# A change to a kernel

A Trainium2 kernel in Tile. Each change is traced through the code before it is run; then its result is given, and at the end why.

## The inputs

From the reference program:

~~~python
D_MODEL = 1024
BATCH = 1
SEQ = 512
DEPTH = 2
DA_HEADS = 8
DA_HEAD_DIM = 64
DA_WIDTH = DA_HEADS * 2 * DA_HEAD_DIM
SSD_WIDTH = D_MODEL
SSD_HEAD_DIM = 64
SSD_HEADS = SSD_WIDTH // SSD_HEAD_DIM
SSD_GROUPS = 2
SSD_STATE = 128
SSD_CONV = 4
SSD_CHUNK = 128
SSD_CONV_DIM = SSD_WIDTH + 2 * SSD_GROUPS * SSD_STATE
SW_HEADS = 16
SW_KV_HEADS = 2
SW_GQ = SW_HEADS // SW_KV_HEADS
SW_HEAD_DIM = 64
SW_WIDTH = SW_HEADS * SW_HEAD_DIM
SW_KV_WIDTH = SW_KV_HEADS * SW_HEAD_DIM
WINDOW = 128
Q_BLOCK = 128
EPS = 1e-5
N_EVEN = (DEPTH + 1) // 2
N_ODD = DEPTH // 2
EVEN_IN = 4 * DA_WIDTH + SSD_WIDTH + SSD_CONV_DIM + SSD_HEADS
EVEN_SPLITS = [DA_WIDTH, 2 * DA_WIDTH, 3 * DA_WIDTH, 4 * DA_WIDTH,
               4 * DA_WIDTH + SSD_WIDTH, 4 * DA_WIDTH + SSD_WIDTH + SSD_CONV_DIM]
ODD_IN = 2 * SW_WIDTH + 2 * SW_KV_WIDTH
ODD_SPLITS = [SW_WIDTH, SW_WIDTH + SW_KV_WIDTH, SW_WIDTH + 2 * SW_KV_WIDTH]
DEPTH_2 = 1
HEAD_DIM = 64
SB_HEADS = 4
DSA_HEADS = 4
NSA_HEADS = 4
def setup_inputs(seed=0):
    out = dict(first_inputs(seed))
    for name, value in second_inputs(seed + 1).items():
        if name != "x":
            out[name + "_2"] = value
    return out
def setup_inputs(seed=0):
    import zlib
    import numpy as np
    out = dict(_drawn_inputs(seed))
    spreads = {}
    factors = {'conv_b_a': 2.788,
     'ssd_norm_a': 3.955,
     'lambda_q1_a': 8.0,
     'lambda_k1_a': 8.0,
     'lambda_k2_a': 2.8,
     'subln_a': 6.812,
     'norm_c': 7.126,
     'b_in_c': 4.336,
     'cmp_pos_k_2': 8.0,
     'cmp_pos_v_2': 3.475,
     'norm_mem_q_2': 8.0,
     'norm_mem_kv_2': 6.816,
     'sinks_c': 4.913,
     'norm_ffn_2': 8.0}
    for name, (base, spread) in spreads.items():
        noise = np.random.default_rng([zlib.crc32(name.encode()), seed]).standard_normal(out[name].shape)
        drawn = base * np.exp(spread * noise) if base else spread * noise
        out[name] = __import__('jax').numpy.asarray(drawn.astype(out[name].dtype))
    for name, factor in factors.items():
        out[name] = (out[name] * factor).astype(out[name].dtype)
    return out
~~~

## The kernel

This version passes the check below. Parts that the changes do not touch are left out, as marked.

~~~python
import functools
import math
from contextlib import ExitStack
import numpy as np
import concourse.bass as bass
from concourse import mybir
F32 = mybir.dt.float32
F32R = mybir.dt.float32r
AF = mybir.ActivationFunctionType
OP = mybir.AluOpType
AX = mybir.AxisListType
S = 512
P = 128
# ... lines 14 to 16 left out
EPS6 = 1e-6
LOWEST = float(np.finfo(np.float32).min)
SLOPE_A = [2.0 ** -(h + 1) for h in range(8)]
SLOPE_C = [2.0 ** (-0.5 * (h + 1)) for h in range(16)]
# ... lines 21 to 48 stand in the diff
    n = w.shape[1] // P
    u = np.zeros((n, P, 8, P), np.float32)
    u[:, :, :kt] = w.reshape(kt, P, n, P).transpose(2, 1, 0, 3)
    return u
# ... lines 53 to 57 left out
def weight_units(a):
    d = {}
    wa = a["w_in_a"][0]
    for key, off, n in (("q", 0, 8), ("k", 1024, 8), ("v", 2048, 8), ("g", 3072, 8), ("z", 4096, 8), ("xbc", 5120, 12)):
        for j, u in enumerate(_units(wa[:, off:off + n * P], 8)):
            d[key, j] = u
# ... lines 64 to 69 left out
    for key, off, n in (("cq", 0, 8), ("ck", 1024, 1), ("cv", 1152, 1), ("cg", 1280, 8)):
        for j, u in enumerate(_units(wc[:, off:off + n * P], 8)):
            d[key, j] = u
# ... lines 73 to 85 left out
    for name, parts in (("kbi", ("k_b", "k_idx")), ("ksw", ("k_sel", "k_win")), ("kvc", ("k_cmp", "v_cmp")),
                        ("vbs", ("v_b", "v_sel"))):
        d[name, 0] = _units(np.concatenate([c[p] for p in parts], 1), 8)[0]
# ... lines 89 to 103 left out
    for key, off in (("fa", 0), ("fb", FF * P)):
        for j, u in enumerate(_units(wf[:, off:off + FF * P], 8)):
            d[key, j] = u
# ... lines 107 to 146 left out
NCOLS = sum(n for _, n in COLS)
def const_tables():
# ... lines 149 to 153 left out
    small = [
        ("ident", np.eye(P)),
# ... lines 156 to 163 left out
    small = np.concatenate([np.asarray(v, f) for _, v in small], 1)
    d = p + 384 - np.arange(S)[None, :]
    inv = np.power(f(10000.0), -np.arange(0, 64, 2, dtype=f) / f(64)).astype(f)
    ang = np.arange(S, dtype=f)[None, :] * inv[:, None]
# ... lines 168 to 172 left out
SMALL = [("ident", P), ("tri", P), ("lmin", P), ("masked", P), ("strict", P), ("dsamin", P), ("tc", 256),
         ("cmp", P)]
NSMALL = sum(n for _, n in SMALL)
BIGS = {"ta": 0, "tm": 1, "cos": 2, "sin": 3}
def pack(a, order):
    units = weight_units(a)
    assert sorted(map(str, units)) == sorted(map(str, order))
    w = np.stack([units[k] for k in order])
    cols = np.concatenate([np.asarray(v, np.float32) for _, v in data_cols(a)], 1)
    small, big = const_tables()
    w2 = lambda w: np.concatenate([w, w], 1)
    return {
# ... lines 185 to 188 left out
        "xt": np.ascontiguousarray(a["x"][0].T).reshape(8, P, S),
# ... lines 190 to 195 left out
NUNITS = 53 + 16 + 18 + 8 + 17 + 24 + 6 + 8 + 2 + 4 + 2 + 44 + 24
SHAPES = {"w": (NUNITS, P, 8, P), "cols": (P, NCOLS), "small": (P, NSMALL), "big": (4, P, S), "xt": (8, P, S),
          "memt": (8, P, 256), "cw1k": (P, 16, P), "cw1v": (P, 16, P), "cw2k": (P, P), "cw2v": (P, 64)}
class Lane:
    def __init__(self, b, engine, name):
        self.b, self.engine, self.name = b, engine, name
    def __getattr__(self, op):
        f = getattr(self.engine, op)
        def call(out, *args, **kw):
            aps = [a for a in (*args, *kw.values()) if isinstance(a, bass.AP)]
            outs = [out]
            if op == "tensor_tensor_reduce":
# ... lines 208 to 242 stand in the diff
        self.lead, self.leading, self.xkey, self.since = 0, [], None, 0
        pool = lambda name, bufs, **kw: ctx.enter_context(tc.tile_pool(name=name, bufs=bufs, **kw))
        self.cp = pool("consts", 1)
        self.wrp = pool("wraw", 3)
        self.wsp = pool("wsplit", WSPLIT)
        self.tp = pool("t", NT)
        self.sp = pool("small", 4)
        self.dram = pool("park", 1, space=bass.MemoryType.DRAM)
        self.ps = pool("psum", 2, space=bass.MemoryType.PSUM)
# ... lines 252 to 264 left out
        self.ident = self.cst["ident"]
        self.mhalf = self.cp.tile([P, 8], F32, name="mhalf")
        nc.gpsimd.memset(self.mhalf, -0.5)
        nc.scalar.activation(self.cp.tile([P, 8], F32, name="first"), self.mhalf, AF.Exp)
        self.ones = {}
        for n in (1, 128, 512, 1024):
# ... lines 271 to 345 stand in the diff
            if got is None:
                a[0], a[2] = None, 0.0
                return True
            if got[0] == "done":
                self.done.add(got[1])
            elif got[0] == "on":
                a[2] = self.when(*got[1:]) - SLACK
            elif got[0] == "at":
                a[2] = got[1]
            elif got[0] == "need":
                a[0], a[2] = got[1], 0.0
        return False
    def take(self):
        self.o_free -= 1
        if not self.o_free:
            self.done.discard("o")
# ... lines 362 to 375 stand in the diff
                self.active.append(e)
                self.step(e)
    def force(self):
        moved = False
        for a in list(self.active):
            moved |= self.step(a)
        for e in list(self.queue):
            if moved and sum(a[3] for a in self.active if a[0] in self.done) >= self.conc:
                break
            if self.ready(e):
                self.queue.remove(e)
                self.active.append(e)
# ... lines 388 to 394 stand in the diff
                self.now = min(t)
                return True
            return any(a[0] in self.done for a in self.active + self.queue) and bool(t)
        return moved
    def wait(self, key):
        while key not in self.done:
            assert self.force(), (key, self.active, self.queue)
    def drain(self):
        while self.active or self.queue:
            assert self.force(), (self.active, self.queue)
    def tasks(self, tasks):
        pend = []
        def finish():
            for key, g in pend:
                for _ in g:
                    pass
                self.done.add(key)
            pend.clear()
        for key, after, fn in tasks:
# ... lines 414 to 418 left out
            if len(pend) == PSUM_BUFS["mm"] + (EXTRA if self.xkey not in self.done else 0):
                self.wait(self.xkey)
                finish()
            g = fn()
            next(g)
            pend.append((key, g))
            if not self.leading and self.xkey in self.done:
                finish()
        self.flush()
        self.wait(self.xkey)
        finish()
    def t(self, name, dtype=F32):
        return self.tp.tile([P, S], dtype, name=name, tag="t")
# ... lines 432 to 442 stand in the diff
        return t
# ... lines 444 to 465 stand in the diff
            self.convert()
        self.order.append(key)
        hi, lo = self.ready_units.pop(0)
        while len(self.ready_units) < AHEAD and len(self.order) + len(self.ready_units) < NUNITS:
            self.convert()
        while len(self.raws) < FETCH and len(self.order) + len(self.ready_units) + len(self.raws) < NUNITS:
            self.fetch()
        return hi, lo
    def k3(self, p, hi, lo, x, k, sl, last, n):
        mm = self.T.matmul
        xh, xl = x[k]
        mm(p[:, :n], hi[:, sl], xh[:, :n], start=k == 0, stop=False)
        mm(p[:, :n], hi[:, sl], xl[:, :n], start=False, stop=False)
        mm(p[:, :n], lo[:, sl], xh[:, :n], start=False, stop=k == last)
    def mms(self, p, hi, lo, x, slots, n=S):
# ... lines 481 to 487 stand in the diff
        p = self.p("x" if PSUM_BUFS["mm"] < k <= PSUM_BUFS["mm"] + EXTRA else "mm")
        if self.lead:
            self.lead -= 1
            self.leading.append((p, hi, lo))
# ... lines 492 to 494 left out
        else:
            self.mms(p, hi, lo, x, range(len(x)), n)
        return p
    def flush(self):
        if self.leading:
# ... lines 500 to 506 stand in the diff
        hi = self.t(name + "h", F32R)
        self.A.copy(hi[:, :n], src)
        lo = self.t(name + "l", F32R)
        self.V.tensor_sub(lo[:, :n], src, hi[:, :n].bitcast(F32))
        return hi, lo
    def stack(self, t, name):
        V, A = self.V, self.A
        u, d = self.t(name + "u", F32R), self.t(name + "d", F32R)
        top, low = slice(0, 64), slice(64, P)
        A.copy(u[top], t[top])
        A.copy(d[low], t[low])
# ... lines 518 to 523 left out
    def scaled_split(self, h, w, n=S):
        nc = self.nc
        hi = self.t("xh", F32R)
        self.A.activation(hi[:, :n], h[:, :n], AF.Copy, scale=w)
        lo = self.t("xl", F32R)
        self.V.scalar_tensor_tensor(lo[:, :n], h[:, :n], w, hi[:, :n].bitcast(F32), op0=OP.mult, op1=OP.subtract)
        return hi, lo
    def addsq(self, acc, src, n=S, scale=1.0, eng=None, last=False):
        nc = self.nc
        sq = self.t("sq")
        self.A.activation(sq[:, :n], src, AF.Square, scale=scale)
        if acc is None:
# ... lines 536 to 538 left out
        (eng or self.G).tensor_add(acc[:, :n], acc[:, :n], sq[:, :n])
        return acc
    def mean(self, acc, width, n=S):
        p = self.p("x")
        acc = acc if isinstance(acc, tuple) else (acc,)
# ... lines 544 to 548 left out
    def rstd(self, acc, width, eps, n=S):
# ... lines 550 to 553 left out
        self.G.tensor_tensor(r, v, self.mhalf[:, :nb], op=OP.pow)
        return r
    def spread(self, r, n=S, name="rstd"):
        nb = n // P
        p = self.p("x")
        for b in range(nb):
            self.T.transpose(p[:, b * P:(b + 1) * P], r[:, b:b + 1].to_broadcast([P, P]), self.ident)
        t = self.t(name)
        self.A.copy(t[:, :n], p[:, :n])
        return t
    def norm(self, acc, eps, box, key):
# ... lines 565 to 568 left out
        box.append(self.spread(c))
        yield "done", key
        yield
    def transposes(self, src, blocks=4):
        p = self.p("x")
        for b in range(blocks):
            self.T.transpose(p[:, b * P:(b + 1) * P], src[:, b * P:(b + 1) * P], self.ident)
        return p
# ... lines 577 to 595 stand in the diff
        for j in prev:
            x.append(self.scaled_split(h[j], w[:, j:j + 1]))
            acc = self.addsq(acc, h[j], last=j == 7)
        box = []
        self.xkey, self.since = key, len(self.order)
        self.lead = LEAD if x0 else LEAD_A
        self.start_now(self.norm(acc, eps, box, key))
        return x, box
    def phase_a(self, h, prev):
        nc, mm = self.nc, self.T.matmul
# ... lines 606 to 612 stand in the diff
        V.tensor_scalar_mul(hcb, col["conv_b"], 0.5)
        lamt, lam2, lamv, w08 = one("lamt", 128), one("lam2", 2), one("lamv", 2), one("w08", 1)
        V.tensor_mul(lamt, col["lam"][:, :128], col["lam"][:, 128:])
        V.tensor_reduce(lam2, lamt.rearrange("p (a b) -> p a b", a=2), axis=AX.X, op=OP.add)
        A.activation(lam2, lam2, AF.Exp)
        lambda_init = 0.8 - 0.6 * math.exp(0.0)
# ... lines 619 to 622 left out
        def silu_half(half, name):
            th = self.t(name)
            A.activation(th, half, AF.Tanh)
            V.scalar_tensor_tensor(th, th, 1.0, half, op0=OP.add, op1=OP.mult)
# ... lines 627 to 629 left out
        raw, ab, u, w, w2, dt, dA, cs, dec, cd = (one(n) for n in
                                                  ("dtraw", "dtab", "dtu", "dtw", "dtw2", "dt", "dA", "cs", "dec", "cd"))
        dt4, dec4, cd4 = d3(dt), d3(dec), d3(cd)
        D = {}
        def conv_task(j, name):
# ... lines 635 to 638 left out
            A.activation(y, xp, AF.Identity, scale=hcw[:, 4 * j + 3:4 * j + 4], bias=hcb[:, j:j + 1])
            for tap in (2, 1, 0):
                d = 3 - tap
                V.scalar_tensor_tensor(y[:, d:], xp[:, :S - d], hcw[:, 4 * j + tap:4 * j + tap + 1], y[:, d:],
                                       op0=OP.mult, op1=OP.add)
            D[name] = silu_half(y, name[0])
        def half_task(key, name):
            p = self.proj(key, x)
# ... lines 647 to 655 left out
        def dt_gen():
            dtT = D.pop("dtT")
            yield "on", dtT
            p = self.p("x")
            for c in range(4):
                self.T.transpose(p[:, c * 32:(c + 1) * 32], dtT[:32, c * P:(c + 1) * P], self.ident[:32, :32])
            V.tensor_add(d3(raw), p[:, :P].rearrange("p (c h) -> p c h", c=4)[:, :, :16],
                         col["dt_bias"][:, None, :].to_broadcast([P, 4, 16]))
            V.scalar_tensor_tensor(ab, raw, -1.0, raw, op0=OP.mult, op1=OP.min)
            A.activation(u, ab, AF.Exp)
            V.tensor_scalar_add(w, u, 2.0)
            V.reciprocal(w, w)
# ... lines 668 to 736 left out
                    V.tensor_mul(r3(pv), r3(D["prev", g, c]), cd4[:, c, 8 * g:8 * g + 8, None].to_broadcast([P, 8, 64]))
# ... lines 738 to 881 left out
        def head_end(h_):
            yield "need", ("pv", h_, 3)
            for n in "qk":
                D.pop((n, h_))
            D.pop(("vn", h_))
            po = D.pop(("o", h_))
            sq, o = self.t("sq"), self.t("at")
            A.activation(sq, po, AF.Square)
            A.copy(o, po)
# ... lines 891 to 897 left out
            V.scalar_tensor_tensor(o, o, w08, D.pop(("g", h_)), op0=OP.mult, op1=OP.mult)
            yield
            yield "need", ("q", 7)
            D["ya", h_] = self.split(o, "ya")
        P_ = functools.partial
        tasks = [("dt", None, dt_task)]
        self.add(dt_gen(), "dt")
        for g in range(2):
# ... lines 906 to 908 left out
            for J in range(4 * g, 4 * g + 4):
                tasks.append((("xs", J), None, P_(conv_task, J, ("xs", J))))
                self.add(xs_gen(J), ("xs", J))
            self.add(states(g), ("xs", 4 * g + 3))
            for J in range(4 * g, 4 * g + 4):
                tasks.append((("z", J), None, P_(half_task, ("z", J), ("z", J))))
# ... lines 915 to 924 left out
        for j in range(8):
            h[j] = self.t("h")
            self.dma(h[j], self.aps["xt"][j])
        self.wait(("gn", 1))
        ybs = [D.pop(("yb", J)) for J in range(8)]
# ... lines 930 to 933 left out
        yas = [D.pop(("ya", h_)) for h_ in range(8)]
# ... lines 935 to 937 left out
            yield j
    def phase_c(self, h, prev):
        nc, mm = self.nc, self.T.matmul
# ... lines 941 to 947 stand in the diff
        V.tensor_mul(sks, col["sinks"], col["islope_c"])
        D = {}
        def out(p, scale, bias, name):
            t = self.t(name)
            V.tensor_mul(t, p, rb[0])
            A.activation(t, t, AF.Identity, scale=scale, bias=bias)
            return t
        def k_task():
# ... lines 956 to 958 left out
            kd = [self.t("kd") for _ in range(2)]
            for kv in range(2):
                r = slice(64 * kv, 64 * kv + 64)
                self.dma(kd[kv][:64], k[r])
                self.dma(kd[kv][64:], k[r])
            self.start_now(k_gen(kd))
        def k_gen(kd):
            for kv in range(2):
                yield "on", kd[kv]
                D["k", kv] = self.split(kd[kv], "kd")
# ... lines 969 to 973 left out
        def v_gen():
            yield "on", D["vt"]
            D["v"] = self.t("v")
            A.copy(D["v"], self.transposes(D.pop("vt")))
# ... lines 978 to 991 left out
        def chain(j, i0):
# ... lines 993 to 999 left out
            for hh in range(2):
                hd = 2 * j + hh
                one = slice(hd, hd + 1)
# ... lines 1003 to 1005 left out
                for c, (i, o, w) in enumerate(segs):
                    k0 = (i + 1) * P - w
                    self.logits(p[:, c * 256:(c + 1) * 256], q[hh], D["k", kv], slice(i * P, (i + 1) * P), slice(k0, k0 + 256))
# ... lines 1009 to 1012 left out
                for c, (i, o, w) in enumerate(segs):
                    A.activation(L[:, o:o + w], L[:, o:o + w], AF.Exp, scale=SLOPE_C[hd], bias=nm[:, c:c + 1],
                                 accum_out=sm[:, c:c + 1])
# ... lines 1016 to 1071 left out
    def mem_prepare(self, after):
        nc = self.nc
        V, A = self.V, self.A
# ... lines 1075 to 1078 left out
        def prepare():
# ... lines 1080 to 1084 left out
            for k in range(0, 8, 2):
                m, hi, lo = mem[k // 2], self.t("mxh", F32R), self.t("mxl", F32R)
# ... lines 1087 to 1099 left out
            self.membox.append(self.spread(c, 256))
# ... lines 1101 to 1103 left out
    def mem_tasks(self):
        nc = self.nc
        V, A = self.V, self.A
        def v_gen(j, t):
            yield "on", t
            p = self.transposes(t, 2)
            A.copy(self.mv[:, :, j * P:(j + 1) * P], p[:, :256].rearrange("p (b c) -> p b c", b=2))
# ... lines 1111 to 1120 left out
        return [(("mkv", j), "norm_mem", functools.partial(task, j)) for j in range(4)]
    def phase_b(self, h, prev):
        nc, mm = self.nc, self.T.matmul
        col, cst = self.col, self.cst
        V, A, G = self.V, self.A, self.G
# ... lines 1126 to 1128 left out
        for j in prev:
            x.append(self.scaled_split(h[j], wm[:, j:j + 1]))
            a1 = self.addsq(a1, h[j], last=j == 7)
            a2 = self.addsq(a2, h[j], scale=col["final"][:, j:j + 1], last=j == 7)
        rb = []
        def norm2():
# ... lines 1135 to 1140 left out
            G.tensor_tensor(c, v, self.mhalf, op=OP.pow)
# ... lines 1142 to 1144 left out
            rb.append(self.spread(c2))
# ... lines 1146 to 1150 left out
            for j in range(8):
                V.scalar_tensor_tensor(h[j], h[j], col["final"][:, j:j + 1], r1, op0=OP.mult, op1=OP.mult)
                self.dma(park[j], h[j])
                h[j] = None
                yield
# ... lines 1156 to 1162 stand in the diff
        def evac(p, scale, name):
            t = self.t(name)
            if scale is None:
                V.tensor_mul(t, p, rb[0])
            else:
                V.scalar_tensor_tensor(t, p, scale, rb[0], op0=OP.mult, op1=OP.mult)
            return t
        def plain(name, key, scale=None, stacked=None):
            p = self.proj(key, x)
            yield
            T[name] = evac(p, scale, "pl")
            if stacked:
                T[stacked] = self.stack(T.pop(name), "qs")
        def twice(name, key):
            p = self.proj(key, x)
            yield
            for hh, r in enumerate(halves):
                d = T[name, hh] = self.t("kd")
                V.tensor_mul(d[r], p[r], rb[0][r])
                self.dma(d[halves[1 - hh]], d[r])
            self.start_now(twice_gen(name))
        def twice_gen(name):
            for hh in range(2):
                yield "on", T[name, hh]
                T[name, hh] = self.split(T[name, hh], "kd")
            yield "done", name
        def rope(name, key, scale=None, rows=P, post=None, stacked=None):
            p = self.proj(key, x)
            yield
            t, u = evac(p, scale, "rp"), self.t("rpu")
            for b in range(0, rows, 64):
                self.dma(u[b:b + 32], t[b + 32:b + 64])
                self.dma(u[b + 32:b + 64], t[b:b + 32])
            self.start_now(rope_gen(name, t, u, rows, post, stacked))
        def rope_gen(name, t, u, rows, post, stacked):
            yield "on", u
            G.tensor_mul(t[:rows], t[:rows], cos[:rows])
# ... lines 1200 to 1204 left out
            for half, n in enumerate(post or ()):
                d = T[n] = self.t(n)
                r = slice(64 * half, 64 * half + 64)
                self.dma(d[:64], t[r])
                self.dma(d[64:], t[r])
            for n in post or ():
                yield "on", T[n]
                T[n] = self.split(T[n], n)
# ... lines 1213 to 1215 left out
        def tok(src, name):
            yield "on", T[src]
            T[name] = self.t("tok")
            A.copy(T[name], self.transposes(T[src]))
# ... lines 1220 to 1285 left out
        bias = {0: tm[:, 384:]}
# ... lines 1287 to 1383 left out
        def compress():
            yield "need", ("r", "kvc")
            kvc = T["kvc"]
            for b in range(2):
# ... lines 1388 to 1392 left out
                src = bass.AP(tensor=st.tensor, offset=st.offset, ap=[st.ap[0], [2, 16], [16, 31]])
# ... lines 1394 to 1500 left out
        def up_task(b, u):
# ... lines 1502 to 1504 left out
            hi, lo = self.unit(("up", b, u))
# ... lines 1506 to 1519 left out
        for w in MAIN_B.split():
            k = int(w[-1]) if w[-1].isdigit() else 0
            n = w.rstrip("0123")
            half = range(4) if n[-1] == "a" else range(4, 8)
            if n == "st":
                task(plain, ("qa", k), ("q_a", k), 0.125, stacked=("qas", k))
                tasks.append((("ka", k), None, P_(twice, ("kas", k), ("k_a", k))))
                task(plain, ("va", k), ("v_a", k))
            elif n == "kbi":
                task(rope, "kbi", ("kbi", 0), post=("kb", "ki"))
            elif n == "qi":
                task(rope, ("qi", k), ("q_idx", k), stacked=("qi", k))
            elif n == "vwg":
                task(plain, "vwgt", ("vwg", 0))
            elif n == "qb":
                task(rope, ("qb", k), ("q_b", k), 0.125, stacked=("qb", k))
            elif n == "vbs":
                task(plain, "vbs", ("vbs", 0))
            elif n == "kvc":
                task(rope, "kvc", ("kvc", 0), None, 64)
            elif n == "qc":
                task(rope, ("qc", k), ("q_c", k), 0.125, stacked=("qcs", k))
            elif n == "ksw":
                task(rope, "ksw", ("ksw", 0), post=("ks", "kw"))
            elif n in ("ga", "gb"):
                for j in half:
                    tasks.append((("gm", k, j), None, P_(gm_task, k, j)))
            elif n in ("ua", "ub"):
                u = half[0] // 4
                tasks.append((("up", k, u), ("ob", k, 1), P_(up_task, k, u)))
        for w in BACK_B.split():
# ... lines 1551 to 1556 left out
            elif n == "tw":
                self.add(tok("vwgt", "vwg"), "vwgt")
            elif n == "tb":
                self.add(tok("vbs", "vbn"), "vbs")
            elif n == "se":
                self.add(select(k), "vwg")
            elif n == "dsa":
                for i in range(4):
                    self.add(dsa(k, i), ("qb", k))
            elif n == "cp":
# ... lines 1567 to 1569 left out
            elif n == "nsa":
# ... lines 1571 to 1574 left out
        self.pool_lo = False
        for j in range(8):
            h[j] = self.t("h")
            self.dma(h[j], park[j])
        y = [mg[j][1] for j in range(8)]
        for j in range(8):
            p = self.proj(("ob", j), y)
            V.scalar_tensor_tensor(h[j], p, 0.5, h[j], op0=OP.mult, op1=OP.add)
            yield j
    def phase_q(self, h, prev):
# ... lines 1585 to 1591 stand in the diff
            p = self.proj(("mq", j), x)
            yield
            D["q", j] = self.t("mq")
            V.scalar_tensor_tensor(D["q", j], p, 0.125, rb[0], op0=OP.mult, op1=OP.mult)
        def chain(j, i0):
# ... lines 1597 to 1599 left out
            for r in halves:
# ... lines 1601 to 1607 left out
                for c in range(2):
                    b = slice(c * 256, (c + 1) * 256)
                    A.activation(L[:, b], p[:, b], AF.Exp, bias=mx[:, c:c + 1], accum_out=sm[:, c:c + 1])
                V.reciprocal(sm, sm)
                for c in range(2):
                    b = slice(c * 256, (c + 1) * 256)
                    V.tensor_scalar_mul(L[:, b], L[:, b], sm[:, c:c + 1])
                es.append(L)
            yield
            pts = []
            for L in es:
                yield "on", L
                p = self.transposes(L)
                pts.append(self.t("pt"))
                A.copy(pts[-1], p)
# ... lines 1623 to 1636 left out
            if i0 == 2:
                y[j] = self.split(po, "ym")
# ... lines 1639 to 1643 left out
        self.tasks([(("mq", j), None, functools.partial(q_task, j)) for j in range(2)])
        self.drain()
        for u in range(2):
            hi, lo = self.unit(("mo", u))
            for j in range(4 * u, 4 * u + 4):
                p = self.p("mm")
                self.mms(p, hi, lo, [y[0], y[1]], [2 * (j - 4 * u), 2 * (j - 4 * u) + 1])
                V.tensor_add(h[j], p, h[j])
                yield j
    def phase_f(self, h, prev):
        nc = self.nc
        V, A, G = self.V, self.A, self.G
        x, rb = self.start(h, prev, self.col["norm_ffn"], EPS6, "norm_f")
        for part, (k0, k1) in enumerate(FF_PARTS):
# ... lines 1658 to 1666 left out
            def b_task(f):
# ... lines 1668 to 1671 left out
                a = a_.pop(f)
                G.tensor_mul(a, a, b)
                act[f] = self.split(a, "act")
            tasks = []
            for f in range(k0, k1):
                tasks += [(("fa", f), None, functools.partial(a_task, f)), (("fb", f), None, functools.partial(b_task, f))]
# ... lines 1678 to 1688 left out
        for half in range(2):
            c = slice(256 * half, 256 * half + 256)
            sums = [acc[:, c]]
            for j, (hi, lo) in zip(range(8 - HALVED, 8), units):
                p = self.p("mm")
                for k, (xh, xl) in enumerate(act):
                    self.k3(p, hi, lo, {k: (xh[:, c], xl[:, c])}, k, k, len(act) - 1, 256)
# ... lines 1696 to 1698 left out
                sums.append(sq)
            r.append(self.spread(self.rstd(tuple(sums), 1024, EPS6, 256), 256))
        for half in range(2):
            c = slice(256 * half, 256 * half + 256)
            for j in range(8):
                V.scalar_tensor_tensor(h[j][:, c], h[j][:, c], self.col["norm_fin"][:, j:j + 1], r[half][:, :256],
                                       op0=OP.mult, op1=OP.mult)
                self.dma(self.out[j][:, c], h[j][:, c])
    def run(self, stages="ACBQF"):
        nc = self.nc
        V = self.V
        h = [self.t("h") for _ in range(8)]
        self.dma(self.col["norm_a"], self.aps["cols"][:, :8])
        loads = {"x": iter(range(8))}
        for w in FIRST.split():
            if w == "x":
                j = next(loads["x"])
                self.dma(h[j], self.aps["xt"][j])
# ... lines 1717 to 1723 stand in the diff
        self.dma(self.small, self.aps["small"])
        prev = iter(range(8))
        for st in stages:
# ... lines 1727 to 1730 left out
            prev = getattr(self, "phase_" + st.lower())(h, prev)
            if st == "F":
                return
        for j in prev:
# ... lines 1735 to 1744 stand in the diff
    import concourse.tile as _tile
    from concourse.bass_utils import run_bass_kernel_spmd as _run
    a = {k: np.asarray(v) for k, v in inputs.items()}
    nc = _bacc.Bacc("TRN2", target_bir_lowering=False, num_devices=1)
    aps = {k: nc.dram_tensor(f"in_{k}_dram", s, F32, kind="ExternalInput").ap() for k, s in SHAPES.items()}
    out = nc.dram_tensor("out_0_dram", (8, P, S), F32, kind="ExternalOutput").ap()
    with _tile.TileContext(nc, schedule_with_timeline_sim=True) as tc:
        order = build(tc, aps, out)
    arrays = {f"in_{k}_dram": v for k, v in pack(a, order).items()}
    r = _run(nc, [arrays], core_ids=[0])
    o = np.asarray(r.results[0]["out_0_dram"]).reshape(1024, S)
    return np.ascontiguousarray(o.T).reshape(1, S, 1024)
~~~

## The check

Each version is built for the chip and then run in the instruction-level simulator with its race detector on. The run must end, and the outputs must be finite and agree with the reference within bounds. A version can fail by a data race, a semaphore race, a deadlock, NaN or inf, wrong values, a read of memory that it has not written, or a refusal by the build. The simulator fills memory that was never written with NaN and refuses most reads of bytes that still belong to an earlier tile. Tile gives a tile its slot at its first write; tiles of one tag take their slots in the order in which the code first writes them, while other ready work may be reordered; a deadlock over slots is found when the kernel is built.

## Change 1, to the kernel above

~~~diff
--- before.py
+++ after.py
@@ -21,28 +21,22 @@
 FF = 22
 NT = 74
 PSUM_BUFS = {"mm": 3, "x": 4, "o": 1}
-CREDIT = 8000.0
-PACE = 0.0
-PRIO = 0
-LEAD = 2
+LEAD, LEAD_A, EXTRA = 2, 3, 1
 HALVED = 3
-LEAD_A = 3
-FIRST = "x 0a x 1a x 2a x 0b 1b x x 2b x x"
-CONV = "x 0a x 1a x 2a x 0b 1b x x 2b x x"
 WSPLIT = 3
 POOL_FROM = 6
 PARK = ("va", 0)
-EXTRA = 1
-LATENCY = 400.0
-SLACK = -3000.0
-BACK = 1000.0
-AHEAD = 2
+FIRST = "x 0a x 1a x 2a x 0b 1b x x 2b x x"
+CONV = "x 0a x 1a x 2a x 0b 1b x x 2b x x"
+SLACK = 0.0
+PACE = 0.0
+AHEAD, FETCH = 2, 2
 POOL_A, POOL_B = True, True
-FETCH = 2
-MANUAL = set()
-STARTING = {mybir.EngineType.Activation, mybir.EngineType.DVE}
-RATE_A, RATE_C, RATE_B = 0.8, 0.8, 0.8
 CONC_A, CONC_C, CONC_B = 4, 4, 4
+GAP = {"V": {"V": 127, "A": 130, "G": 155, "T": 230, "D": 1350}, "A": {"V": 140, "A": 145, "G": 160, "T": 265, "D": 1350},
+       "G": {"V": 75, "A": 75, "G": 105, "T": 135, "D": 1350}, "T": {"V": 197, "A": 197, "G": 197, "T": 0, "D": 1350},
+       "D": {"V": 950, "A": 950, "G": 950, "T": 950, "D": 2300}}
+ENGINES = {mybir.EngineType.PE, mybir.EngineType.Activation, mybir.EngineType.DVE, mybir.EngineType.Pool}
 MAIN_B = "st0 st1 kbi qi0 qi1 vwg qb0 qb1 vbs ga0 gb0 ua0 ub0 kvc qc0 qc1 ksw ga1 gb1 ua1 ub1 ga2 gb2 ua2 ub2"
 BACK_B = "st0 tw se1 st1 se2 se3 tb dsa0 dsa1 cp nsa0 nsa1"
 def _units(w, kt):
@@ -208,35 +202,47 @@
                 outs.append(aps.pop())
             if "accum_out" in kw:
                 outs.append(kw["accum_out"])
-            self.b.enter(self.name, op, outs, aps)
-            return f(out, *args, **kw)
+                aps.remove(kw["accum_out"])
+            n = max(a.free_size() for a in (*outs, *aps))
+            psum = any(a.space == bass.MemoryType.PSUM for a in aps)
+            if self.name == "V":
+                fast = (op.startswith("tensor_scalar") or op == "tensor_copy") and not psum
+                ns = 69 + n * (6.25 if op == "reciprocal" else 0.521 if fast else 1.042)
+                if op in ("scalar_tensor_tensor", "tensor_tensor_scan"):
+                    ns += 61
+            elif self.name == "A":
+                ns = (51 if psum else 93) + 0.834 * n
+                ns += 94 * sum(isinstance(kw.get(a), bass.AP) for a in ("scale", "bias", "accum_out"))
+            else:
+                ns = 300 + 165 * n if kw.get("op") == OP.pow else 148 + 2.104 * n
+            self.b.enter(self.name, ns, outs, aps, functools.partial(f, out, *args, **kw))
         return call
 class Tensor:
     def __init__(self, b, engine):
         self.b, self.engine = b, engine
     def matmul(self, out, lhsT, rhs, **kw):
         n = out.free_size()
-        m = out.shape[0]
         if lhsT.dtype == F32R:
-            ns = 0.4225 * n if n >= 256 else 1.67 * n
+            ns = (n if n >= 256 else 4 * n) / 2.4 + 3
         else:
-            ns = (1.67 if m > 64 else 1.05) * n
-        self.b.enter_pe(ns, out, (lhsT, rhs))
-        return self.engine.matmul(out, lhsT, rhs, **kw)
+            ns = (4 * n if out.shape[0] > 64 else 3 * n) / 2.4
+        self.b.enter("T", max(ns, 106), [out], [lhsT, rhs], functools.partial(self.engine.matmul, out, lhsT, rhs, **kw))
     def transpose(self, out, src, ident):
-        self.b.enter_pe(0.87 * out.free_size(), out, (src,))
-        return self.engine.transpose(out, src, ident)
+        ns = 0.86 * out.free_size()
+        self.b.enter("T", ns, [out], [src], functools.partial(self.engine.transpose, out, src, ident))
 class Build:
     def __init__(self, ctx, tc, aps, out):
         self.ctx, self.tc, self.nc, self.aps, self.out = ctx, tc, tc.nc, aps, out
         nc = self.nc
         self.order, self.raws, self.ready_units, self.pool_lo = [], [], [], False
         self.done, self.queue, self.active = {None, "o"}, [], []
-        self.credit, self.rate, self.conc = 0.0, 0.4, 4
+        self.conc = 4
         self.o_free = PSUM_BUFS["o"]
-        self.now, self.written, self.read = 0.0, {}, {}
+        self.now, self.written, self.read, self.program = 0.0, {}, {}, []
         self.busy = {"V": [], "A": [], "G": [], "D": []}
-        self.banks = {t: [None] * n for t, n in PSUM_BUFS.items()}
+        self.floor = {"V": 0.0, "A": 0.0, "G": 0.0, "D": 0.0}
+        self.slots = {**{t: [None] * n for t, n in PSUM_BUFS.items()}, "raw": [None] * 3, "whi": [None] * WSPLIT,
+                      "wlo": [None] * WSPLIT}
         self.before = {}
         self.V, self.A, self.G = Lane(self, nc.vector, "V"), Lane(self, nc.scalar, "A"), Lane(self, nc.gpsimd, "G")
         self.T = Tensor(self, nc.tensor)
@@ -271,75 +277,76 @@
             t = self.cp.tile([P, P], F32, name=f"ones{n}")
             nc.gpsimd.memset(t, 1.0 / n)
             self.ones[n] = t
-    def enter(self, lane, op, outs, ins):
-        n = max(a.free_size() for a in (*outs, *ins))
-        if lane == "V":
-            fast = (op.startswith("tensor_scalar") or op == "tensor_copy") and all(a.space != bass.MemoryType.PSUM for a in ins)
-            ns = 60 + n * (6.4 if op == "reciprocal" else 0.52 if fast else 1.04)
-        elif lane == "A":
-            ns = 170 + 0.71 * n
+    def ends(self, table, name, lane):
+        return max((t + GAP[w][lane] for w, t in table.get(name, {}).items()), default=0.0)
+    def enter(self, lane, ns, outs, ins, fn):
+        ins = {a.tensor.name for a in ins}
+        outs = {a.tensor.name for a in outs}
+        t = max((self.ends(self.written, a, lane) for a in ins), default=0.0)
+        for o in outs:
+            for table in (self.written, self.read):
+                for a in (o, self.before.get(o)):
+                    for w, end in table.get(a, {}).items():
+                        t = max(t, end + (0 if w == lane else GAP[w][lane]))
+        if lane == "T":
+            start = max(t, self.now)
+            self.now = start + ns
         else:
-            ns = 30 + 2.3 * n
-        names = [a.tensor.name for a in ins]
-        t = max([self.written.get(a, 0.0) for a in names] + [self.now - BACK])
-        for a in outs:
-            a = a.tensor.name
-            t = max(t, self.read.get(a, 0.0), self.written.get(a, 0.0) - LATENCY)
-        end = self.place(lane, t, ns)
-        for a in names:
-            self.read[a] = max(self.read.get(a, 0.0), end)
-        for a in outs:
-            self.written[a.tensor.name] = end + LATENCY
+            start = self.place(lane, t, ns)
+        for table, names in ((self.read, ins), (self.written, outs)):
+            for a in names:
+                d = table.setdefault(a, {})
+                d[lane] = max(d.get(lane, 0.0), start + ns)
+        self.program.append((start - (GAP["V"]["D"] if lane == "D" else 0), len(self.program), fn))
     def place(self, lane, t, ns):
         b = self.busy[lane]
         k = len(b)
         while k and b[k - 1][0] >= t + ns:
             k -= 1
-        at = t
         while True:
-            lo = b[k - 1][1] if k else 0.0
-            at = max(t, lo)
+            at = max(t, b[k - 1][1] if k else self.floor[lane])
             if k == len(b) or b[k][0] - at >= ns:
                 break
             k += 1
         b.insert(k, (at, at + ns))
-        del b[:-80]
-        return at + ns
-    def enter_pe(self, ns, out, ins):
-        o = out.tensor.name
-        t = max([self.now] + [self.written.get(a.tensor.name, 0.0) for a in ins])
-        old = self.before.get(o)
-        if old:
-            t = max(t, self.read.get(old, 0.0) + 60)
-        self.now = t + ns
-        self.written[o] = self.now + LATENCY
-    def dma(self, out, src, eng=None):
-        (eng or self.nc.sync).dma_start(out, src)
-        o, i = out.tensor.name, src.tensor.name
-        at = self.place("D", max(self.written.get(i, 0.0), self.read.get(o, 0.0), 600.0, self.now - BACK), out.nbytes() / 360.0)
-        self.written[o] = at + 1900
+        if len(b) > 400:
+            self.floor[lane] = b[199][1]
+            del b[:200]
+        return at
+    def slot(self, tile, key):
+        b = self.slots[key]
+        old = min(b, key=lambda a: self.ends(self.read, a, "T")) if key == "x" else b[0]
+        b.remove(old)
+        b.append(tile.tensor.name)
+        self.before[tile.tensor.name] = old
+        return tile
+    def dma(self, out, src):
+        self.enter("D", out.nbytes() / 360.0, [out], [src], functools.partial(self.nc.sync.dma_start, out, src))
     def when(self, *objects):
         t = 0.0
         for o in objects:
             if isinstance(o, bass.AP):
-                t = max(t, self.written.get(o.tensor.name, 0.0))
+                t = max(t, self.ends(self.written, o.tensor.name, "T"))
             elif o is not None:
                 t = max(t, self.when(*o))
         return t
+    def issue(self):
+        for _, _, fn in sorted(self.program, key=lambda a: a[:2]):
+            fn()
     def add(self, gen, need=None):
         self.queue.append([need, gen, 0.0, 1])
     def start_now(self, gen):
         self.active.append([None, gen, 0.0, 0])
     def at(self, a):
-        t = max(a[2], self.read.get(self.banks["x"][0], 0.0) - SLACK)
-        return max(t, self.read.get(self.banks["o"][0], 0.0) - SLACK) if a[0] == "o" else t
+        bank = lambda key: min(self.ends(self.read, o, "T") for o in self.slots[key]) - SLACK
+        t = max(a[2], bank("x"))
+        return max(t, bank("o")) if a[0] == "o" else t
     def ready(self, a):
         return a[0] in self.done and self.at(a) <= self.now
     def step(self, a):
         while self.ready(a):
-            t, a[0] = self.now, None
+            a[0] = None
             got = next(a[1], StopIteration)
-            self.credit -= self.now - t
             if got is StopIteration:
                 self.active.remove(a)
                 return True
@@ -362,14 +369,11 @@
     def give(self):
         self.o_free += 1
         self.done.add("o")
-    def tick(self, ns):
-        self.credit = min(self.credit + ns * self.rate, CREDIT)
+    def tick(self):
         for a in list(self.active):
-            if self.credit <= 0:
-                break
             self.step(a)
         for e in list(self.queue):
-            if self.credit <= 0 or sum(a[3] for a in self.active if a[0] in self.done) >= self.conc:
+            if sum(a[3] for a in self.active if a[0] in self.done) >= self.conc:
                 break
             if self.ready(e):
                 self.queue.remove(e)
@@ -388,7 +392,6 @@
                 moved |= self.step(e)
                 if moved:
                     break
-        self.credit = 0.0
         if not moved:
             t = [self.at(a) for a in self.active + self.queue if a[0] in self.done]
             if t and min(t) > self.now:
@@ -432,11 +435,7 @@
     def s(self, n, name):
         return self.sp.tile([P, n], F32, name=name, tag=f"s{n}", bufs=12 if n <= 8 else 4)
     def p(self, tag):
-        p = self.ps.tile([P, S], F32, name="ps_" + tag, tag=tag, bufs=PSUM_BUFS[tag])
-        b = self.banks[tag]
-        self.before[p.tensor.name] = b.pop(0)
-        b.append(p.tensor.name)
-        return p
+        return self.slot(self.ps.tile([P, S], F32, name="ps_" + tag, tag=tag, bufs=PSUM_BUFS[tag]), tag)
     def big(self, name):
         t = self.t("tab_" + name)
         self.dma(t, self.aps["big"][BIGS[name]])
@@ -444,22 +443,22 @@
     def fetch(self):
         n = self.fetched()
         if n < NUNITS:
-            with self.tc.high_priority(offset=PRIO if self.order else 0):
-                raw = self.wrp.tile([P, 8, P], F32, name="raw")
-                self.dma(raw, self.aps["w"][n])
+            raw = self.slot(self.wrp.tile([P, 8, P], F32, name="raw"), "raw")
+            self.dma(raw, self.aps["w"][n])
             self.raws.append(raw)
     def fetched(self):
         return len(self.order) + len(self.ready_units) + len(self.raws)
+    def parts(self):
+        return [self.slot(self.wsp.tile([P, 8, P], F32R, name=n), n) for n in ("whi", "wlo")]
     def convert(self):
         if not self.raws:
             self.fetch()
         if self.raws:
             raw = self.raws.pop(0)
-            with self.tc.high_priority(offset=PRIO if self.order else 0):
-                hi = self.wsp.tile([P, 8, P], F32R, name="whi")
-                self.A.copy(hi, raw)
-                lo = self.wsp.tile([P, 8, P], F32R, name="wlo")
-                (self.G if self.pool_lo and self.fetched() >= self.since + POOL_FROM else self.V).tensor_sub(lo, raw, hi.bitcast(F32))
+            hi, lo = self.parts()
+            self.A.copy(hi, raw)
+            pool = self.pool_lo and self.fetched() >= self.since + POOL_FROM
+            (self.G if pool else self.V).tensor_sub(lo, raw, hi.bitcast(F32))
             self.ready_units.append((hi, lo))
     def unit(self, key):
         while not self.ready_units:
@@ -481,7 +480,7 @@
         last = len(slots) - 1
         for k, sl in enumerate(slots):
             self.k3(p, hi, lo, x, k, sl, last, n)
-            self.tick(3 * 0.42 * n)
+            self.tick()
     def proj(self, key, x, n=S):
         hi, lo = self.unit(key)
         k = len(self.order) - self.since
@@ -500,7 +499,7 @@
             for k in range(8):
                 for p, hi, lo in self.leading:
                     self.k3(p, hi, lo, self.lead_x, k, k, 7, S)
-                self.tick(len(self.leading) * 3 * 0.42 * S)
+                self.tick()
             self.leading = []
         self.lead = 0
     def split(self, src, name, n=S):
@@ -577,19 +576,18 @@
     def start(self, h, prev, w, eps, key):
         x, acc, x0 = [], None, key != "norm_a"
         if key == "norm_a":
-            with self.tc.manual_schedule(engines=STARTING):
-                for c in CONV.split():
-                    if c == "x":
-                        j = next(prev)
-                        x.append(self.scaled_split(h[j], w[:, j:j + 1]))
-                    else:
-                        u, half = int(c[0]), c[1] == "b"
-                        if not half:
-                            self.ready_units.append(tuple(self.wsp.tile([P, 8, P], F32R, name=n) for n in ("whi", "wlo")))
-                        k = slice(4 * half, 4 * half + 4)
-                        hi, lo = self.ready_units[u]
-                        self.A.copy(hi[:, k], self.raws[u][:, k])
-                        self.V.tensor_sub(lo[:, k], self.raws[u][:, k], hi[:, k].bitcast(F32))
+            for c in CONV.split():
+                if c == "x":
+                    j = next(prev)
+                    x.append(self.scaled_split(h[j], w[:, j:j + 1]))
+                else:
+                    u, half = int(c[0]), c[1] == "b"
+                    if not half:
+                        self.ready_units.append(self.parts())
+                    k = slice(4 * half, 4 * half + 4)
+                    hi, lo = self.ready_units[u]
+                    self.A.copy(hi[:, k], self.raws[u][:, k])
+                    self.V.tensor_sub(lo[:, k], self.raws[u][:, k], hi[:, k].bitcast(F32))
             del self.raws[:LEAD_A]
             for j in range(8):
                 acc = self.addsq(acc, h[j], eng=self.V, last=j == 7)
@@ -606,7 +604,7 @@
         col, cst = self.col, self.cst
         V, A, G = self.V, self.A, self.G
         x, rb = self.start(h, prev, col["norm_a"], EPS5, "norm_a")
-        self.rate, self.conc, self.pool_lo = RATE_A, CONC_A, POOL_A
+        self.conc, self.pool_lo = CONC_A, POOL_A
         one = lambda name, n=64: self.cp.tile([P, n], F32, name=name)
         hcw, hcb = one("hcw", 48), one("hcb", 12)
         V.tensor_scalar_mul(hcw, col["conv_w"], 0.5)
@@ -941,7 +939,7 @@
         col, cst = self.col, self.cst
         V, A, G = self.V, self.A, self.G
         x, rb = self.start(h, prev, col["norm_c"], EPS5, "norm_c")
-        self.rate, self.conc = RATE_C, CONC_C
+        self.conc = CONC_C
         bq, bg, sks = (self.cp.tile([P, n], F32, name=m) for m, n in (("bq", 8), ("bg", 8), ("sks", 16)))
         V.tensor_mul(bq, col["b_c"][:, :8], col["qscale_c"])
         V.tensor_scalar_mul(bg, col["b_c"][:, 10:18], 0.5)
@@ -1156,7 +1154,7 @@
         park = self.dram.tile([8, P, S], F32, name="park")
         self.xkey, self.lead, self.since = "norm_b", LEAD, len(self.order)
         self.start_now(norm2())
-        self.rate, self.conc, self.pool_lo = RATE_B, CONC_B, POOL_B
+        self.conc, self.pool_lo = CONC_B, POOL_B
         cos, sin = self.big("cos"), self.big("sin")
         T, ob, mg, gm = {}, {}, {}, {}
         halves = (slice(0, 64), slice(64, 128))
@@ -1585,7 +1583,7 @@
         nc, mm = self.nc, self.T.matmul
         V, A, G = self.V, self.A, self.G
         x, rb = self.start(h, prev, self.col["norm_mq"], EPS6, "norm_q")
-        self.rate, self.conc = 1.0, 4
+        self.conc = 4
         D, y = {}, {}
         halves = (slice(0, 64), slice(64, 128))
         def q_task(j):
@@ -1717,7 +1715,7 @@
             else:
                 u, half = int(w[0]), w[1] == "b"
                 if not half:
-                    self.raws.append(self.wrp.tile([P, 8, P], F32, name="raw"))
+                    self.raws.append(self.slot(self.wrp.tile([P, 8, P], F32, name="raw"), "raw"))
                 k = slice(4 * half, 4 * half + 4)
                 self.dma(self.raws[u][:, k], self.aps["w"][u, :, k])
         self.dma(self.cols, self.aps["cols"])
@@ -1735,10 +1733,10 @@
             self.dma(self.out[j], h[j])
 def build(tc, aps, out, stages="ACBQF"):
     with ExitStack() as ctx:
-        if MANUAL:
-            ctx.enter_context(tc.manual_schedule(engines=MANUAL))
+        ctx.enter_context(tc.manual_schedule(engines=ENGINES))
         b = Build(ctx, tc, aps, out)
         b.run(stages)
+        b.issue()
     return b.order
 def kernel(**inputs):
     import concourse.bacc as _bacc
~~~

### Trace

1. The diff, in order.
   - Constants: CREDIT, PRIO, LATENCY, BACK, RATE_*, MANUAL and STARTING go. GAP and ENGINES arrive. SLACK goes from -3000 to 0. NT = 74, WSPLIT = 3 and PSUM_BUFS stay.
   - `Lane`: a new cost model; the builder call becomes a partial handed to `enter`.
   - `Tensor`: matmul and transpose are also deferred.
   - `Build.__init__`: adds `program`, `floor` and `slots` for the PSUM tags, raw, whi and wlo.
   - `enter`, `place`, `slot`, `dma`, `issue`, `at`: each instruction gets a start time, and `issue` emits all of them sorted by it.
   - `tick`: credit is removed.
   - `p`, `fetch`, `parts`, `convert`, `start`, `run`: raw, whi, wlo and PSUM tiles pass through `slot`.
   - Phases: `self.rate` is no longer set; `self.conc` still is.
   - `build`: `manual_schedule(engines=ENGINES)` over PE, Activation, DVE and Pool, then `b.issue()`.

2. Does the sort keep a read after its write? `t = max((self.ends(self.written, a, lane) ...` gives start >= writer end + GAP. For V to T, GAP is 230, so the reader has the larger key. A DMA key is start - 1350. A DMA that reads a V result starts at V end + 1350 or later, so its key is at least V's end. DMA after DMA has both keys shifted and a gap of 2300. Dataflow through one tile keeps its order.

3. Does it keep a write after a read of the same tile? For each out, `self.read` and `self.written` are scanned. Another lane adds its GAP; the same lane adds 0, but the end is still later than the start. Reader on V and DMA writer: start >= end + 1350, key >= end. In-place ops such as `A.activation(t, t, ...)` are covered by both tables. Equal keys fall back to `len(self.program)`. This closes.

4. Are some instructions issued at once, ahead of the deferred ones? The printed ones are the memsets of `mhalf` and `ones` and the first Exp. They run in `__init__` and depend on nothing deferred, so their constants are written before any reader. No other direct call is visible.

5. `aps.remove(kw["accum_out"])`: the AP is in `kw.values()`, so it is in the list. `outs` still carries it, so later readers of `sm` see a written time. Operands passed to the engines are unchanged, so no legality question arises.

6. Weights. `slot` for "raw" takes `b[0]`, and `before` makes the DMA start after the reads of the tile three back. Trip 0: old is None, `ends` is 0. Trip 3: old is raw 0, whose readers are the A copy and the V subtract. whi and wlo behave alike with three entries. PE start times are monotonic, since `start = max(t, self.now)`, so PE keeps generation order. These tags are modelled.

7. PSUM "x". `old = min(b, key=...)` picks the smallest read end, and an unread tile has 0.0. The extra projection tile held in "x" until `xkey` can therefore be evicted from the model by the mean tile. Its bank is then uncounted, and the model can admit a fifth tile. This is a possible trouble only.

8. The "t" tag. `def t` is still `return self.tp.tile([P, S], dtype, name=name, tag="t")`, with no `slot` call, so `before` has no entry. What then bounds how early a first write into a "t" tile is placed? In `enter`, only its inputs. Formerly `dma` had `self.now - BACK` in its max, and above all the instruction was emitted at its place in the code regardless of the estimate. Now the estimate is the order.

9. End of phase A: `h[j] = self.t("h")`, `self.dma(h[j], self.aps["xt"][j])`. The source is an input DRAM tensor never written, so `written` is empty. The destination is a fresh name, so `read` and `written` are empty, and `before.get(o)` is None. `ends(table, None, ...)` is 0. So t = 0.0.

10. `place("D", 0.0, 728)`: the tile holds 128 * 512 * 4 = 262144 bytes; /360 gives 728 ns. The list is walked back to the beginning, and the first gap of 728 ns is taken. `floor["D"]` is 0 until the list passes 400 entries. Up to the reload phase A has 53 weight units plus loads, well below that. The opening loads fill perhaps the first 15 us. After them one 1456 ns fetch follows each unit, whose 24 matmuls cost about 24 * 216 = 5.2 us. Gaps are ample. All eight reloads land near the start of phase A, with keys another 1350 lower.

11. The same happens to other loads. `self.big("cos")` and `self.big("sin")` of phase B read `aps["big"]`, again t = 0. By then the D list has about 53 + 16 + 18 + 8 + 4 units and some copies, far from 400, so they too fall into phase A. The `h[j]` reload from `park[j]` depends only on the park write (plus 2300), so eight more tiles move to the beginning of phase B although their use is at its end.

12. What does this do to slots? A tile takes its slot at first write, and writes within a tag follow the order emitted. In that order eight reloads, cos and sin take 10 of 74 slots early in phase A. They are held through A and C into B. The code drops `h[j]` (`h[j] = None` in phase B) and reloads it so that those slots serve the phase. The saving is gone, while the x splits alone take 16.

13. Can a full tag drain by itself? ENGINES fixes the queue order of PE, Activation, DVE and Pool. If V or A reaches a first write with 74 tiles held, it waits. Held tiles such as cos or the reloaded h are freed only by instructions much later. Others need readers behind the blocked write in the same fixed queue. SP being outside ENGINES does not help, because the order of first writes in the tag is kept. That closes into a cycle once live tiles exceed 74.

14. Does the peak exceed 74? The phase middles are left out, so the exact count cannot be formed. Other first writes on V, A and G can also be backfilled earlier without any slot bound, because `place` has no lower limit tied to `self.now`. Nothing in the printed scheduler bounds live "t" tiles at 74.

15. Forecast: values and dependencies hold, and Tile orders the accesses. The "x" eviction is a lesser risk. The fault met first should be the unmodelled "t" tag: loads with t = 0 seize slots whole phases early, and fixed engine queues then wait for slots freed only behind themselves. The build is expected to find that deadlock.

Verdict before the run: it deadlocks (chance of passing: 14 in 100).

### Result

The version deadlocked.

~~~text
DeadlockException: Deadlock detected!
Tile raw_160 (needed by I-3223, InstDMACopy from kernel.py::335) is waiting for a slot of tag 'raw' (without tag= or offset=, a tile's tag is its name) of pool 'wraw' (bufs=3); all of that tag's slots are held by raw_151, raw_152, raw_156.
Tile whi_154 (needed by I-3178, InstTensorCopy from kernel.py::335) is waiting for a slot of tag 'whi' (without tag= or offset=, a tile's tag is its name) of pool 'wsplit' (bufs=3); all of that tag's slots are held by whi_106, whi_110, whi_114.
If the tiles on a line above must be live at the same time, raise bufs= for their tag or give some of them another tag.
  line 1749, in kernel: with _tile.TileContext(nc, schedule_with_timeline_sim=True) as tc:
~~~

## Trying a fix

The A copy of whi_154 waits for whi_106, whi_110 and whi_114; raw_160 only waits behind the raws that such copies read. The numbers fit LEAD_A's three units: the first `unit` fetches raw_151 and raw_152, the second converts whi_154. But their matmuls enter only in `flush`, so `self.read` knows just the V subtracts and `enter` places the copy too early. Likely PE then needs something behind it on A or V. The sort in `issue` made that estimate the order. LEAD = 2 repeats it one unit later. Conversion ahead must wait until the lead is flushed. The same slip, a slot judged free before its later readers are known, stands in the "x" choice and in the unmodelled t and s tags (steps 7 and 8). `issue` knows every last use, so it can supply those edges.

~~~diff
--- before.py
+++ after.py
@@ -240,4 +240,5 @@
         self.o_free = PSUM_BUFS["o"]
         self.now, self.written, self.read, self.program = 0.0, {}, {}, []
+        self.tags = {}
         self.busy = {"V": [], "A": [], "G": [], "D": []}
         self.floor = {"V": 0.0, "A": 0.0, "G": 0.0, "D": 0.0}
@@ -298,5 +299,5 @@
                 d = table.setdefault(a, {})
                 d[lane] = max(d.get(lane, 0.0), start + ns)
-        self.program.append((start - (GAP["V"]["D"] if lane == "D" else 0), len(self.program), fn))
+        self.program.append((start - (GAP["V"]["D"] if lane == "D" else 0), len(self.program), fn, ins, outs))
     def place(self, lane, t, ns):
         b = self.busy[lane]
@@ -320,4 +321,7 @@
         b.append(tile.tensor.name)
         self.before[tile.tensor.name] = old
+        return self.tagged(tile, key, len(b))
+    def tagged(self, tile, key, n):
+        self.tags[tile.tensor.name] = (key, n)
         return tile
     def dma(self, out, src):
@@ -332,5 +336,28 @@
         return t
     def issue(self):
-        for _, _, fn in sorted(self.program, key=lambda a: a[:2]):
+        last, used, wrote, held, keyed = {}, {}, {}, {}, []
+        for _, i, _, ins, outs in self.program:
+            last.update(dict.fromkeys(ins | outs, i))
+        for key, i, fn, ins, outs in self.program:
+            names = sorted(ins | outs)
+            for a in names:
+                if a in self.tags and a not in used:
+                    tag, n = self.tags[a]
+                    b = held.setdefault(tag, [])
+                    if len(b) >= n:
+                        dead = [o for o in b if last[o] < i]
+                        if dead:
+                            old = min(dead, key=used.get)
+                            b.remove(old)
+                            key = max(key, used[old])
+                    b.append(a)
+                    used[a] = key
+            key = max([key] + [wrote.get(a, key) for a in ins] + [used.get(o, key) for o in outs])
+            for a in names:
+                used[a] = max(used.get(a, key), key)
+            for o in outs:
+                wrote[o] = key
+            keyed.append((key, i, fn))
+        for _, _, fn in sorted(keyed, key=lambda a: a[:2]):
             fn()
     def add(self, gen, need=None):
@@ -432,7 +459,8 @@
         finish()
     def t(self, name, dtype=F32):
-        return self.tp.tile([P, S], dtype, name=name, tag="t")
+        return self.tagged(self.tp.tile([P, S], dtype, name=name, tag="t"), "t", NT)
     def s(self, n, name):
-        return self.sp.tile([P, n], F32, name=name, tag=f"s{n}", bufs=12 if n <= 8 else 4)
+        bufs = 12 if n <= 8 else 4
+        return self.tagged(self.sp.tile([P, n], F32, name=name, tag=f"s{n}", bufs=bufs), f"s{n}", bufs)
     def p(self, tag):
         return self.slot(self.ps.tile([P, S], F32, name="ps_" + tag, tag=tag, bufs=PSUM_BUFS[tag]), tag)
@@ -466,5 +494,5 @@
         self.order.append(key)
         hi, lo = self.ready_units.pop(0)
-        while len(self.ready_units) < AHEAD and len(self.order) + len(self.ready_units) < NUNITS:
+        while not self.lead and len(self.ready_units) < AHEAD and len(self.order) + len(self.ready_units) < NUNITS:
             self.convert()
         while len(self.raws) < FETCH and len(self.order) + len(self.ready_units) + len(self.raws) < NUNITS:
~~~

Three ready units cover LEAD_A and two cover LEAD, so the guard should need no conversion before `flush`; afterwards every reused weight slot has its matmuls entered. `issue` raises keys along data edges and from a dead tile's last use to the next tile's first write, so a tag cannot fill against its own frees. What remains is whether generation order itself keeps the t tiles within 74 and the x tiles within 4, and tiles made in lines left out. Chance of passing: 66 in 100.

The patched version passed the check.

The run confirms the patched version as a whole, which was not run on a chip. No run tested the guard or the edges in `issue` alone. By the code, "it can supply those edges" does not hold for `whi_154`: the matmuls on `whi_106` are entered after its copy, so `last[o] < i` fails and `issue` adds no edge. Only the guard reaches that reuse. The patch cures the fault; it gives up entering conversions ahead during the lead. "LEAD = 2 repeats it one unit later" is false: there too the second `unit` call meets an unentered reader. "a tag cannot fill" overstates: without a dead tile no edge is added. `at` still counts an unread tile as 0.

## Why change 1 failed

The rule comes from the new code and the message: a slot's reuse time is valid only once its last readers have been entered. While leading projections wait in `self.leading`, those readers are missing. The message does not name what the leading matmuls wait for; that it stands behind the early copy on A or V is inferred from the fixed order. The earlier passing kernel had the same `unit` loop, but its `MANUAL` was empty, so other ready work could be reordered past a conversion that waited for its slot.

On a chip. The build stops while the instructions are being ordered, so no program exists and nothing reaches a chip.

The trace in hindsight. The forecast was right, but by a wrong cause: step 15 blames "the unmodelled "t" tag", while the message names `raw` and `whi`. Step 13 has the right kind of cycle, a first write blocking its own release in a fixed queue. Step 6 is false: "These tags are modelled" fails for `whi` and `wlo`, because it tried raw trips only and never ran `lead`. Steps 10 to 14 rest partly on left-out phases; whether "t" would also block was not run, since the patched version adds its slot edges together with the guard. Step 7's unread tile counting as 0.0 is real, though the message does not show it; `issue` now adds edges by last use, while `slot` and `at` keep that estimate.

To carry over. When a kernel sorts instructions by modelled time under fixed engine order, check at each slot reuse that the old tile's last readers are already entered, especially where matmuls are postponed as in `self.leading`.
